# A change to a kernel

A Trainium2 kernel in raw Bass. Each change is traced through the code before it is run; then its result is given, and at the end why.

## The inputs

From the reference program:

~~~python
D_MODEL = 1024
BATCH = 1
SEQ = 256
DEPTH = 4
N_MIXERS = 3
HEAD_DIM = 64
N_HEADS = 12
MIX_WIDTH = N_HEADS * HEAD_DIM
N_MEM = 256
N_MEM_HEADS = 4
MEM_WIDTH = N_MEM_HEADS * HEAD_DIM
ROPE_DIM = HEAD_DIM // 4
ROPE_THETA = 500000.0
POS_OFFSET_RANGE = 8192
IDX_HEADS = 8
IDX_DIM = 64
TOPK_MAX = 256
QBLOCK_A = 64
DIL_PAIRS = ((128, 1), (512, 4), (2048, 16))
B_GROUP_HEADS = 4
B_V_DIM = MIX_WIDTH // B_GROUP_HEADS
MOBA_BLOCK = 256
MOBA_TOPK = 3
QBLOCK_C = 16
D_FF = -(-8 * D_MODEL // (3 * 256)) * 256
ALPHA = (2 * DEPTH) ** 0.25
BETA = (8 * DEPTH) ** -0.25
LN_EPS = 1e-5
WIDTH_A = 3 * MIX_WIDTH + IDX_HEADS * IDX_DIM + IDX_HEADS + IDX_DIM + MEM_WIDTH
WIDTH_BC = 3 * MIX_WIDTH + MEM_WIDTH
DEPTH_2 = 2
RW_HEADS = 8
RW_HEAD = 64
RW_DIM = RW_HEADS * RW_HEAD
RW_LORA_W = 64
RW_LORA_A = 64
RW_LORA_G = 128
RW_SPLITS = [RW_DIM, 2 * RW_DIM, 3 * RW_DIM, 3 * RW_DIM + RW_LORA_W,
             3 * RW_DIM + RW_LORA_W + RW_LORA_A]
SG_GROUPS = 4
SG_CHUNK = 128
def setup_inputs(seed=0):
    out = dict(first_inputs(seed))
    for name, value in second_inputs(seed + 1).items():
        if name != "x":
            out[name + "_2"] = value
    return out
def setup_inputs(seed=0):
    import zlib
    import numpy as np
    out = dict(_drawn_inputs(seed))
    spreads = {}
    factors = {'mem_ln_g': 8.0,
     'mem_ln_b': 5.239,
     'idx_kn_g': 6.04,
     'idx_kn_b': 8.0,
     'rw_w2_2': 8.0,
     'rw_a0_2': 2.786,
     'rw_k_k_2': 6.945,
     'rw_k_a_2': 4.851,
     'rw_gn_g_2': 8.0,
     'rw_gn_b_2': 8.0,
     'sg_ln_g_2': 8.0,
     'sg_ln_b_2': 8.0,
     'mla_q_norm_2': 8.0,
     'mla_kv_norm_2': 8.0,
     'moe_b_group_2': 8.0,
     'moe_b_expert_2': 8.0}
    for name, (base, spread) in spreads.items():
        noise = np.random.default_rng([zlib.crc32(name.encode()), seed]).standard_normal(out[name].shape)
        drawn = base * np.exp(spread * noise) if base else spread * noise
        out[name] = jnp.asarray(drawn.astype(out[name].dtype))
    for name, factor in factors.items():
        out[name] = (out[name] * factor).astype(out[name].dtype)
    return out
~~~

## The kernel

This version passes the check below. Parts that the changes do not touch are left out, as marked.

~~~python
import math
from contextlib import ExitStack, contextmanager
import numpy as np
import concourse.bass as bass
from concourse import mybir
ALU = mybir.AluOpType
ACT = mybir.ActivationFunctionType
AX = mybir.AxisListType
F32 = mybir.dt.float32
I32 = mybir.dt.int32
U32 = mybir.dt.uint32
P = 128
D = 1024
SEQ = 256
NT = SEQ // P
KD = D // P
MASKED = -1.0e30
TAKEN = -2.0e30
LN_EPS = 1e-5
DEPTH = 4
HEADS, DH = 12, 64
MIX = HEADS * DH
MEM_HEADS = 4
# ... lines 24 to 64 left out
SECOND_LAYERS = DEPTH_2
# ... lines 66 to 69 left out
FIRST_CHUNKS = (((2304, 512), (2816, 328), (0, 512), (512, 512), (1024, 512), (1536, 512), (2048, 256)), BC_CHUNKS, BC_CHUNKS)
# ... lines 71 to 124 left out
    def skip(self, k=1):
        self.n += k
    def next(self, k=1):
        self.n += k
        return self.value()
# ... lines 130 to 139 left out
def rounds(eng, count, per):
    first = {t: t.n for t in per}
# ... lines 142 to 151 left out
def build(nc, A, out):
    ctx = ExitStack()
    with ctx:
# ... lines 155 to 158 left out
        ring = ctx.enter_context(nc.sbuf_tensor("ring", [P, RING, SLOT], F32))
# ... lines 160 to 162 left out
        small = ctx.enter_context(nc.sbuf_tensor("small", [P, 128], F32))
# ... lines 164 to 177 left out
        xT = at(0, KD, SEQ)
        mixT = at(2048, KD, SEQ)
        memT = at(4096, KD, SEQ)
# ... lines 181 to 188 left out
        ATT = QKT + 21 * SEQ + NT * 512
# ... lines 190 to 201 left out
        ki2 = at(ATT, NT, 2, DH)
# ... lines 203 to 220 left out
        PAIR = GATE + 768
# ... lines 222 to 225 left out
        spreadT = at(PAIR + 2560, NT, P)
        pair_y = at(PAIR + 2816, D)
        gathering = at(PAIR + 3840, NT, P)
        gated = at(PAIR + 4096, NT, P)
        moe_sum = at(2048, NT, D)
# ... lines 231 to 278 left out
        bn = small[:, 32:56].rearrange("p (t f) -> p t f", t=NT)
        mean_var = small[:, 56:60].rearrange("p (t f) -> p t f", t=NT)
# ... lines 281 to 291 left out
        lin = psum("lin", 4)
        trp = psum("trp", 2)
        sco = psum("sco", 2)
# ... lines 295 to 297 left out
        proj_done = sem("proj_done")
# ... lines 299 to 307 left out
        pair_turned, pair_PT_done = sem("pair_turned"), sem("pair_PT_done")
# ... lines 309 to 311 left out
        unit_PT_done, unit_summed, unit_stored = sem("unit_PT_done"), sem("unit_summed"), sem("unit_stored")
# ... lines 313 to 317 left out
        pair_out, combined, y_added = sem("pair_out"), sem("combined"), sem("y_added")
# ... lines 319 to 335 left out
        dve_step = sem("dve_step")
        root_asked, root_done = sem("root_asked"), sem("root_done")
# ... lines 338 to 366 left out
        def _(sp):
# ... lines 368 to 380 left out
            def load_chunk(w, c, n, per=4):
                K = w.shape[0]
# ... lines 383 to 570 left out
        def _(pe):
# ... lines 572 to 583 left out
            t_y = Tally(y_added)
            t_taken = Tally(y_taken)
            t_selected, t_out = Tally(selected), Tally(pair_out)
# ... lines 587 to 590 left out
            pairs_done = [0]
# ... lines 592 to 599 left out
            def mm(o, lhsT, rhs, start=True, stop=True):
                return nc.tensor.matmul(o, lhsT, rhs, start=start, stop=stop)
# ... lines 602 to 665 left out
            def linear_chunk(srcT, K, n, after_each=None, fresh=False):
                kt = K // P
                per = min(4, kt)
                pair = 2 * (lin_items[0] % 2)
                lin_items[0] += 1
                if t_proj.due():
                    pe.wait_ge(proj_done, t_proj.value())
                for k0 in range(0, kt, per):
                    s = slot()
                    w = ring[:, s, 0:per * n].rearrange("p (k n) -> p k n", k=per)
                    for t in range(NT):
                        if fresh and (k0 == 0 or t == NT - 1):
                            await_transposes(0 if k0 else (3, 1)[t])
                        for k in range(per):
                            last = mm(lin[:, pair + t, 0:n], srcT[:, k0 + k, t * P:(t + 1) * P], w[:, k, :],
                                      start=k0 + k == 0, stop=k0 + k == kt - 1)
                        if t == NT - 1:
                            last.then_inc(slots_used, 1)
                        if after_each is not None:
                            after_each()
# ... lines 686 to 688 left out
            def next_memory_kv(between):
# ... lines 690 to 692 left out
                if t_proj.due():
                    pe.wait_ge(proj_done, t_proj.value())
# ... lines 695 to 703 left out
            def transposes(pieces, free_slots=0):
                b = tr_items[0] % 2
                tr_items[0] += 1
                if t_tr.due():
                    pe.wait_ge(tr_done, t_tr.value())
                for j, src in enumerate(pieces):
                    ins = nc.tensor.transpose(trp[0:src.free_size(), b, j * P:(j + 1) * P], src, ident[:, :])
                    if j == len(pieces) - 1:
                        ins.then_inc(tr_full, 1)
                    elif free_slots:
                        ins.then_inc(slots_used, 1)
                        free_slots -= 1
                assert not free_slots
# ... lines 717 to 745 left out
            def cross_values(h, layer):
                pe.wait_ge(pt_done, t_pt.next())
                for b in range(2):
                    if t_pv.due():
                        pe.wait_ge(pv_done, t_pv.value())
                    for k in range(NT):
                        if layer and h >= 2:
                            v = xa_late_v[:, k, 256 * (h - 2) + P * b:256 * (h - 2) + P * b + P]
                        else:
# ... lines 755 to 761 stand in the diff
                    j = base + i
                    parts, _, causal_pair = pairs[i]
# ... lines 764 to 774 left out
                def turn(i):
                    j = base + i
                    causal_pair = pairs[i][2]
                    for e in range(2):
                        pe.wait_ge(pair_exps, 2 * j + e + 1)
                        if i > 0:
                            pe.wait_ge(pair_PT_done, 2 * (j - 1) + e + 1)
# ... lines 782 to 786 left out
                def values(i):
                    j = base + i
                    _, v, causal_pair = pairs[i]
# ... lines 790 to 797 stand in the diff
                            c = turned_columns(k, causal_pair)
                            lo = at_column + SEQ - (c.stop - c.start)
                            for e in range(2):
                                last = mm(bank[64 * e:64 * e + 64, lo:at_column + SEQ], weights[e][k] if weights else ones[:, :],
                                          pair_PT[j % 2][:, e, c], start=k == 0, stop=k == NT - 1)
                    last.then_inc(pair_summed, 1)
# ... lines 804 to 817 stand in the diff
                def qk(qb, kb):
                    return [[(qkT[64 * e:64 * e + 64, qb, :], qkT[64 * e:64 * e + 64, kb, :])] for e in range(2)]
                def columns_of(source, lo):
                    return [[source[:, k, lo + 64 * e:lo + 64 * e + 64] for k in range(NT)] for e in range(2)]
                pairs = [(qk(b, 6 + b), columns_of(proj, 1536 + P * b), True) for b in range(HEADS // 2)]
                mem_pairs = [(qk(17 + b, 19 + b), columns_of(mkv, 256 + P * b), False) for b in range(MEM_HEADS // 2)]
                return pairs, mem_pairs
            def unit_scores():
                await_transposes()
                for n, (u, g) in enumerate(UNIT_ITEMS):
# ... lines 828 to 835 left out
                    yield
# ... lines 837 to 842 stand in the diff
                        last = nc.tensor.transpose(trp[:, e, to:to + P], unit_P[u][:, e, lo:lo + P], ident[:, :])
                    last.then_inc(unit_turned, 1)
            def unit_values(u, banks, proj):
                pe.wait_ge(unit_PT_done, 2 * u + 2)
                flat = banks.rearrange("p a b -> p (a b)")
                for j in range(4):
                    for k in range(NT):
                        c = turned_columns(k, True)
                        for e in range(2):
                            v = 1536 + 192 * (2 * u + e) + 64 * j
                            last = mm(flat[64 * e:64 * e + 64, SEQ * (j + 1) - (c.stop - c.start):SEQ * (j + 1)],
                                      proj[:, k, v:v + 64] if j < 3 else ones[:, :], unit_PT[:, e, c], start=k == 0, stop=k == NT - 1)
                last.then_inc(unit_summed, 1)
            def ffn(second_tile=None):
# ... lines 857 to 898 left out
                for u in range(FFN_UNITS):
# ... lines 900 to 903 left out
                    if u == 0:
                        pe.wait_ge(proj_done, t_proj.n + 2)
# ... lines 906 to 932 left out
            def linear_columns(srcT, chunks, between=None, inside=None, fresh=False):
                for c in range(chunks):
                    pair = 2 * (lin_items[0] % 2)
                    lin_items[0] += 1
                    if t_proj.due():
                        pe.wait_ge(proj_done, t_proj.value())
# ... lines 939 to 1115 left out
            def mla():
# ... lines 1117 to 1167 left out
                pairs = []
# ... lines 1169 to 1172 left out
                first = attend_pairs(pairs)
                output_linear(mixT, stored={b: (pair_stored, first + 1 + b) for b in range(KD)})
            def memory_attention(layer):
# ... lines 1176 to 1184 left out
                def first_scores():
                    pe.wait_ge(proj_done, t_proj.n + 1)
# ... lines 1187 to 1189 left out
                first = t_pv.n + 4
                for h in range(0, XA_HEADS, 2):
                    for n in range(2):
                        cross_turn(h + n)
                    if h == 0:
                        pe.wait_ge(proj_done, t_proj.n + 2)
# ... lines 1196 to 1200 left out
            def next_values():
# ... lines 1202 to 1204 left out
                if t_proj.due():
                    pe.wait_ge(proj_done, t_proj.value())
# ... lines 1207 to 1219 left out
            def moe(layer):
# ... lines 1221 to 1254 left out
                def expert_parts(k):
                    parts = []
                    for _ in range(TOGETHER):
# ... lines 1258 to 1261 left out
                def gather():
                    pe.wait_ge(selected, t_selected.next())
                    for half in range(2):
                        for k in range(4):
                            for t in range(NT):
                                last = mm(trp[:, banks[half], k * P:(k + 1) * P], moe_x[:, t, half, k, :], gathering[:, t, :],
                                          start=t == 0, stop=t == NT - 1)
# ... lines 1269 to 1274 stand in the diff
                        else:
                            for s in last_slots:
                                pe.wait_ge(slot_full[s], full[s].next(16))
                        for f in range(2):
                            for r, s in zip(expert_rows, last_slots):
                                wd = slot_rows(s).rearrange("p (k n) -> p k n", k=2)
                                ins = mm(lin[r, n, :], pair_hT[:, 2 + f, r], wd[:, f, n * 512:(n + 1) * 512], start=False, stop=f == 1)
                                if n + f == 2:
# ... lines 1283 to 1288 stand in the diff
                    last.then_inc(combined, 1)
                pe.wait_ge(x_ordered, layer + 1)
                gather()
                t_y.skip(NT)
                for i in range(ROUNDS):
# ... lines 1294 to 1303 left out
                    if i:
                        pe.wait_ge(pair_out, t_out.next())
# ... lines 1306 to 1319 left out
                    if i:
                        pe.wait_ge(y_added, t_y.next())
                        t_y.skip(1)
                    elif values_ahead(layer):
                        pe.wait_ge(proj_done, t_proj.n + 2)
# ... lines 1325 to 1343 left out
                    if i == 0:
                        pe.wait_ge(overflow_known, layer + 1)
# ... lines 1346 to 1355 stand in the diff
                            for slots, lo in (((0, 1), 0), ((2, 3), SEQ)):
                                for k in range(KD):
                                    wk = ring[:, slots[k // 4], :].rearrange("p (k n) -> p k n", k=4)
                                    last = mm(sco[:, 0, lo:lo + SEQ], wk[:, k % 4, f * P:(f + 1) * P], xT[:, k, :],
# ... lines 1360 to 1363 left out
                        for f in range(4):
                            wd = ring[:, 4 + f // 2, :].rearrange("p (k n) -> p k n", k=2)
                            for t in range(NT):
                                for n in range(2):
                                    last = mm(lin[:, 2 * t + n, :], rest_hT[:, f, t * P:(t + 1) * P], wd[:, f % 2, n * 512:(n + 1) * 512],
# ... lines 1369 to 1379 stand in the diff
                if t:
# ... lines 1381 to 1383 left out
            for layer in range(FIRST_LAYERS):
                kind = kind_of(layer)
                proj = projA if kind == 0 else projBC
                width = WIDTH_A if kind == 0 else WIDTH_BC
                widths = [n for _, n in FIRST_CHUNKS[kind]]
                if layer == 0:
                    memory_left = memory_columns()
                    for c, n in enumerate(widths[:3]):
                        linear_chunk(xT, D, n, (lambda: next(memory_left)) if c == 2 else None, c == 0)
# ... lines 1393 to 1395 left out
                    linear(memT, D, 512, True)
                else:
                    await_transposes()
                    linear_by_tile(xT, D, widths[:2], lambda: x_columns(1, 1))
                    linear_chunk(xT, D, widths[2])
                qm = width - MEM_HEADS * DH
                def memory_heads():
                    transposes([proj[:, t, qm + b * P:qm + (b + 1) * P] for b in range(2) for t in range(NT)])
                    transposes([mkv[:, t, b * P:(b + 1) * P] for b in range(2) for t in range(NT)])
                def sequence_head(b0):
                    transposes([proj[:, t, (b0 + b) * P:(b0 + b + 1) * P] for b in range(2) for t in range(NT)])
                def sequence_heads():
                    pe.wait_ge(rope_done, t_rope.next())
# ... lines 1409 to 1436 stand in the diff
                            for step in range(2):
# ... lines 1438 to 1445 left out
                            yield
                if kind == 0:
                    hold(2)
                    pe.wait_ge(rope_done, t_rope.next())
# ... lines 1450 to 1465 stand in the diff
                elif kind == 1:
                    linear_chunk(xT, D, widths[3])
                    for _ in sequence_heads():
                        pass
                    pe.wait_ge(proj_done, t_proj.n + 2)
                    memory_heads()
                    score_units()
                else:
# ... lines 1474 to 1480 stand in the diff
                pairs, mem_pairs = first_block_pairs(kind, proj)
                t_taken.skip(NT)
                if kind == 1:
                    hold(1)
# ... lines 1485 to 1492 stand in the diff
                else:
                    first = attend_pairs(mem_pairs + pairs, last_chunk)
                    output_linear(mixT, 0, order=(0, 1, 2, 3, 6, 7, 4, 5),
                                  stored={b: (pair_stored, first + 1 + (b + 2 if b < 6 else b - 6)) for b in range(KD)})
# ... lines 1497 to 1503 left out
            for layer in range(SECOND_LAYERS):
# ... lines 1505 to 1520 left out
                if layer + 1 < SECOND_LAYERS:
                    even_lin()
                    pe.wait_ge(y_added, t_y.n - 1)
# ... lines 1524 to 1530 left out
        def _(act):
# ... lines 1532 to 1540 left out
            pairs_done = [0]
# ... lines 1542 to 1545 left out
            def evacuate_chunks(K, chunks, dst):
                for lo, n in chunks:
                    act.wait_ge(slots_used, used.next(max(1, K // 512)))
                    pair = 2 * (lin_items[0] % 2)
                    lin_items[0] += 1
                    proj_items[0] += 1
                    nc.scalar.activation(dst[:, :, lo:lo + n], lin[:, pair:pair + 2, 0:n],
                                         ACT.Copy).then_inc(proj_done, 1)
# ... lines 1554 to 1567 left out
            def attend_pairs(kinds, between=None):
                base, count = pairs_done[0], len(kinds)
                pairs_done[0] += count
                def exps(i, e):
                    j, causal_pair = base + i, kinds[i]
                    act.wait_ge(pair_maxima, 2 * j + e + 1)
                    if not causal_pair and j >= 3:
                        act.wait_ge(pair_turned, 2 * (j - 3) + 2)
                    for t in range(NT):
                        c = logit_columns(t, causal_pair)
                        p = pair_P[j % 3][:, e, c]
                        last = nc.scalar.activation(p, p if causal_pair else logit_bank(j, e)[:, c], ACT.Exp, bias=pair_max[:, j % 3, e, t:t + 1],
                                                    scale=-1.0 if causal_pair else 1.0)
                    last.then_inc(pair_exps, 1)
                def turned(i, e):
                    j = base + i
                    act.wait_ge(pair_turned, 2 * j + e + 1)
                    if j >= 2:
                        act.wait_ge(pair_summed, j - 1)
                    n = turned_columns(NT - 1, kinds[i]).stop
                    nc.scalar.activation(pair_PT[j % 2][:, e, 0:n], trp[:, e, 0:n], ACT.Copy).then_inc(pair_PT_done, 1)
                for e in range(2):
                    exps(0, e)
                if between is not None:
                    between()
                for i in range(count):
                    for e in range(2):
                        if i + 1 < count:
                            exps(i + 1, e)
                        turned(i, e)
# ... lines 1598 to 1772 left out
            def moe(layer):
# ... lines 1774 to 1791 left out
                if values_ahead(layer):
                    even_lin()
                    act.wait_ge(slots_used, used.next(2))
                    act.wait_ge(y_added, NT)
                    lin_items[0] += 1
                    proj_items[0] += 1
                    nc.scalar.activation(kept_v, lin[:, 0:2, :], ACT.Copy).then_inc(proj_done, 1)
                for i in range(ROUNDS):
# ... lines 1800 to 1805 left out
                    nc.scalar.activation(spreadT.rearrange("p a b -> p (a b)"), trp[:, banks[1], 0:NT * P], ACT.Copy).then_inc(tr_done, 1)
                    if i + 1 < ROUNDS:
                        gathered()
                    if i == ROUNDS - 1:
                        act.wait_ge(lin_full, t_lin.next())
                        nc.scalar.activation(pair_y[:, 0:512], lin[:, 0, :], ACT.Copy).then_inc(pair_out, 1)
                        act.wait_ge(slots_used, used.next(2 * TOGETHER))
                        nc.scalar.activation(pair_y[:, 512:D], lin[:, 1, :], ACT.Copy).then_inc(pair_out, 1)
                        break
                    act.wait_ge(slots_used, used.next(2 * TOGETHER))
                    nc.scalar.activation(pair_y, lin[:, 0:2, :].rearrange("p a b -> p (a b)"), ACT.Copy).then_inc(pair_out, 1)
# ... lines 1817 to 1819 left out
                if values_ahead(layer):
                    act.wait_ge(proj_done, proj_items[0])
# ... lines 1822 to 1830 left out
            for layer in range(FIRST_LAYERS):
                kind = kind_of(layer)
                proj = projA if kind == 0 else projBC
                chunks = FIRST_CHUNKS[kind]
# ... lines 1835 to 1847 left out
                def sequence_heads(blocks=range(0, 12, 2)):
                    for b in blocks:
                        evacuate_transposes(qkT[:, b:b + 2, :], scale=DH ** -0.5 if b < 6 else 1.0)
                def last_chunk():
                    evacuate_chunks(D, chunks[-1:], proj)
                mem_pairs = [False] * (MEM_HEADS // 2)
                if kind == 0:
                    used.skip(1)
                    for b in (12, 14):
# ... lines 1857 to 1871 stand in the diff
                    evacuate_chunks(D, chunks[3:4], proj)
                    sequence_heads()
                    memory_heads()
                    unit_exponents(0)
                    evacuate_chunks(D, chunks[4:5], proj)
# ... lines 1877 to 1879 left out
                    attend_pairs(mem_pairs)
                    unit_turns(1)
# ... lines 1882 to 1890 stand in the diff
                columns(xT)
# ... lines 1892 to 1896 left out
                columns(xT)
            for layer in range(SECOND_LAYERS):
# ... lines 1899 to 1903 left out
                tile_columns(xT, 0)
# ... lines 1905 to 1919 left out
        def _(pool):
# ... lines 1921 to 1924 left out
            with rounds(pool, ROOTS // 2, {asked: 2}):
                for b in range(2):
                    pool.wait_ge(root_asked, asked.next())
                    nc.gpsimd.tensor_tensor(root_out[:, b, :], root_in[:, b, :], root_power, ALU.pow).then_inc(root_done, 1)
        @block.vector
        def _(dve):
# ... lines 1931 to 1938 left out
            t_root = Tally(root_done)
            t_gm, t_gm_done = Tally(gm_full), Tally(gm_done)
            t_y = Tally(y_added)
            t_taken = Tally(y_taken)
            t_combined, t_selection = Tally(combined), Tally(selection_used)
            root_items = [0]
            pairs_done = [0]
# ... lines 1946 to 1958 left out
            def ask_root(v, op, c, scale=None):
                b, n = root_items[0] % 2, v.shape[1]
                root_items[0] += 1
                if scale is None:
                    V.tensor_scalar(root_in[:, b, 0:n], v, c, None, op).then_inc(root_asked, 1)
                else:
                    V.tensor_scalar(root_in[:, b, 0:n], v, scale, c, ALU.mult, op).then_inc(root_asked, 1)
                return root_out[:, b, 0:n]
            def rsqrt(v, op, c):
                answer = ask_root(v, op, c)
                dve.wait_ge(root_done, t_root.next())
# ... lines 1970 to 1977 left out
            def scaled(rows, t, s, dst=None):
                dst = rows if dst is None else dst
                V.bn_aggr(mean_var[:, t, :], bn[:, t, :]).then_inc(dve_step, 1)
                dve.wait_ge(dve_step, t_step.next())
                rstd = ask_root(mean_var[:, t, 1:2], ALU.add, LN_EPS)
                V.scalar_tensor_tensor(dst[:, t, :], rows[:, t, :], mean_var[:, t, 0:1], ring[:, s, 0:D], ALU.subtract, ALU.mult).then_inc(dve_step, 1)
                dve.wait_ge(dve_step, t_step.next())
                dve.wait_ge(root_done, t_root.next())
# ... lines 1986 to 2045 left out
            def add_groups(u):
                dve.wait_ge(unit_exps, u + 1)
                first, second, third = [[unit_P[u][:, :, unit_columns(t, g)] for t in range(NT)] for g in range(3)]
# ... lines 2049 to 2055 left out
            def store_unit(u, banks):
# ... lines 2057 to 2060 left out
                V.tensor_tensor(mixT[:, 3 * u:3 * u + 3, :], flat[:, 0:3 * SEQ].rearrange("p (j q) -> p j q", j=3),
                                unit_rinv.unsqueeze(1).to_broadcast([P, 3, SEQ]), ALU.mult).then_inc(unit_stored, 1)
                dve.wait_ge(unit_stored, u + 1)
            def attend_pairs(masks, blocks, between=None):
                base, count = pairs_done[0], len(masks)
                pairs_done[0] += count
                def maxima(i):
                    j, mask = base + i, masks[i]
                    dve.wait_ge(pair_logits, j + 1)
                    if j >= 3:
                        dve.wait_ge(pair_turned, 2 * (j - 3) + 2)
                    for e in range(2):
                        if mask is None:
                            ins = V.tensor_reduce(pair_max[:, j % 3, e, :], logit_bank(j, e).rearrange("p (t k) -> p t k", t=NT), AX.X, ALU.max,
                                                  negate=True)
                        else:
                            for t in range(NT):
                                c = logit_columns(t, True)
                                ins = V.tensor_tensor_reduce(pair_P[j % 3][:, e, c], logit_bank(j, e)[:, c], mask[:, t, 0:P * (t + 1)], -1.0, -3 * MASKED,
                                                             ALU.add, ALU.min, pair_max[:, j % 3, e, t:t + 1])
                        ins.then_inc(pair_maxima, 1)
                def store(i):
                    j = base + i
                    bank = lin[:, 2 + j % 2, :]
                    dve.wait_ge(pair_summed, j + 1)
                    V.reciprocal(pair_rinv, bank[:, SEQ:2 * SEQ]).then_inc(dve_step, 1)
                    dve.wait_ge(dve_step, t_step.next())
# ... lines 2088 to 2096 stand in the diff
                    if i > 0:
                        store(i - 1)
                store(count - 1)
            def cross_attention():
                def maxima(h):
                    dve.wait_ge(logit_full, t_logit.next())
                    V.tensor_reduce(negmax[:, h % 2, :], sco[:, h % 2, :].rearrange("p (t k) -> p t k", t=NT), AX.X, ALU.max, negate=True).then_inc(smax_done, 1)
# ... lines 2104 to 2133 left out
            def select_keys():
                for t in range(NT):
# ... lines 2136 to 2140 left out
                    V.tensor_scalar(dsa_mask[:, t, :], idx_score[:, t, :], TAKEN, 1.0, ALU.is_equal, ALU.subtract).then_inc(dve_step, 1)
# ... lines 2142 to 2151 left out
            def centre_and_scale(v, sq, n, eps):
# ... lines 2153 to 2158 left out
                V.tensor_tensor(v, v, spread(s, n), ALU.subtract).then_inc(dve_step, 1)
# ... lines 2160 to 2168 left out
            def mixer_ab():
# ... lines 2170 to 2314 left out
                for t in range(NT):
# ... lines 2316 to 2365 left out
                    pairs = lambda a: a.rearrange("p (h o d) -> p h o d", o=2, d=64)
# ... lines 2367 to 2412 left out
            def route(layer):
# ... lines 2414 to 2425 left out
                for t in range(NT):
# ... lines 2427 to 2438 left out
                    V.tensor_tensor(router[:, t, 10:11], top8[:, t, 1:2], top8[:, t, 0:1], ALU.subtract).then_inc(vec_for_act, 1)
# ... lines 2440 to 2446 left out
                e2, total, norm, first, second = [router[:, :, c:c + 1] for c in (11, 9, 12, 13, 14)]
# ... lines 2448 to 2464 left out
            def gate_columns():
                first, second = [router[:, :, c:c + 1] for c in (13, 14)]
# ... lines 2467 to 2477 left out
            def moe(layer):
# ... lines 2479 to 2486 left out
                def add_combined():
                    for t in (1, 0):
                        dve.wait_ge(combined, t_combined.next())
                        dve.wait_ge(y_added, t_y.next())
                        V.tensor_tensor(moe_sum[:, t, :], moe_sum[:, t, :], lin[:, 2 * (1 - t):2 * (1 - t) + 2, :].rearrange("p a b -> p (a b)"),
                                        ALU.add).then_inc(y_added, 1)
# ... lines 2493 to 2496 left out
                for t in (1, 0):
                    V.tensor_scalar(moe_sum[:, t, :], x[:, t, :], ALPHA_2, None, ALU.mult).then_inc(y_added, 1)
# ... lines 2499 to 2513 left out
                for s in expert_slots(place[0], held_slots(layer)):
# ... lines 2515 to 2520 stand in the diff
                    for t in range(NT):
                        ins = V.scalar_tensor_tensor(late_gates[:, t, :], place_of[:, t, 0:EXPERTS], float(PLACES), gates[:, t, 0:EXPERTS], ALU.is_ge, ALU.mult)
                    ins.then_inc(rest_added[layer], 1)
                    with rounds(dve, EXPERTS, {t_rest_silu: 4, t_output: 1, t_added: 1}) as i:
# ... lines 2525 to 2529 left out
                        for t in range(NT):
                            ins = V.scalar_tensor_tensor(moe_sum[:, t, :], lin[:, 2 * t:2 * t + 2, :].rearrange("p a b -> p (a b)"),
                                                         late_gates[:, t, bass.ds(i, 1)], moe_sum[:, t, :], ALU.mult, ALU.add)
                        ins.then_inc(rest_added[layer], 1)
                    dve.wait_ge(rest_added[layer], t_added.next())
                if layer + 1 < SECOND_LAYERS:
                    passed(2)
# ... lines 2537 to 2566 stand in the diff
            V.memset(ones[:, :], 1.0).then_inc(dve_step, 1)
            dve.wait_ge(dve_step, t_step.next())
# ... lines 2569 to 2591 left out
            V.tensor_scalar(rope_tmp[:, 0, 0:32], rope_tmp[:, 0, 0:32], ROUND, None, ALU.subtract).then_inc(dve_step, 1)
# ... lines 2593 to 2600 left out
            for layer in range(FIRST_LAYERS):
                kind = kind_of(layer)
                proj = projA if kind == 0 else projBC
# ... lines 2604 to 2614 left out
                if kind == 0:
                    dve.wait_ge(proj_done, t_proj.next(kv_ahead + 2))
# ... lines 2617 to 2619 left out
                    for t in range(NT):
                        ki = proj[:, t, 2824:2888]
                        V.tensor_scalar(proj[:, t, 2816:2824], proj[:, t, 2816:2824], (IDX_HEADS * DH) ** -0.5, None, ALU.mult)
                        V.bn_stats(bn[:, t, 0:6], ki).then_inc(dve_step, 1)
                        dve.wait_ge(dve_step, t_step.next())
                        V.bn_aggr(mean_var[:, t, :], bn[:, t, 0:6]).then_inc(dve_step, 1)
                        dve.wait_ge(dve_step, t_step.next())
                        rstd = rsqrt(mean_var[:, t, 1:2], ALU.add, LN_EPS)
                        V.scalar_tensor_tensor(ki, ki, mean_var[:, t, 0:1], ring[:, s, 0:DH], ALU.subtract, ALU.mult).then_inc(dve_step, 1)
                        dve.wait_ge(dve_step, t_step.next())
                        V.scalar_tensor_tensor(ki, ki, rstd, ring[:, s, DH:2 * DH], ALU.mult, ALU.add).then_inc(dve_step, 1)
# ... lines 2631 to 2640 left out
                    dve.wait_ge(proj_done, t_proj.next(3 + 1 - kv_ahead))
# ... lines 2642 to 2644 left out
                else:
                    dve.wait_ge(proj_done, t_proj.next(kv_ahead + 3))
# ... lines 2647 to 2704 left out
~~~

## The check

Each version is built for the chip and then run in the instruction-level simulator with its race detector on. The run must end, and the outputs must be finite and agree with the reference within bounds. A version can fail by a data race, a semaphore race, a deadlock, NaN or inf, wrong values, a read of memory that it has not written, or a refusal by the build. The simulator fills memory that was never written with NaN and refuses most reads of bytes that still belong to an earlier tile. The race detector takes semaphore waits and drains, with what follows from them, as order. Queue order serves between TensorE's matmuls and transposes, except in the row-tile case below; on another engine it does not order a compute instruction's write after an earlier compute instruction's read, whatever the distance. It also counts as data races, when nothing orders them, two engines on one PSUM bank and 32-partition quadrant, reads included; two matmuls from different row tiles of one tiling mode into one bank and quadrant; and two Pool instructions in which different Q7 cores both read or both write the same 16 partitions, the cores being counted from each operand's start partition. A wait on an engine's compute instruction covers its earlier compute instructions. Most reads of SBUF or PSUM bytes last written under another tensor's name are refused, padding included.

## Change 1, to the kernel above

~~~diff
--- before.py
+++ after.py
@@ -755,7 +755,7 @@
                             v = xa_v[:, k, 256 * h + P * b:256 * h + P * b + P]
                         last = mm(cross_bank(h, b), v, PT[:, h % 2, k, :], start=k == 0, stop=k == NT - 1)
                     last.then_inc(pv_full, 1)
-            def attend_pairs(pairs, between=None, banks_free=None):
+            def attend_pairs(pairs, between=None, behind_logits=None, banks_free=None, behind_turns=None):
                 base, count = pairs_done[0], len(pairs)
                 pairs_done[0] += count
                 def logits(i):
@@ -790,8 +790,10 @@
                     pe.wait_ge(pair_PT_done, 2 * j + 2)
                     if j >= 2:
                         pe.wait_ge(pair_stored, j - 1)
-                    if i == 0 and banks_free is not None:
-                        banks_free()
+                    if i == 0:
+                        pe.wait_ge(proj_done, t_proj.n + 2)
+                        if banks_free is not None:
+                            banks_free()
                     bank = lin[:, 2 + j % 2, :]
                     for at_column, weights in ((0, v), (SEQ, None)):
                         for k in range(NT):
@@ -804,14 +806,18 @@
                 logits(0)
                 if between is not None:
                     between()
-                pe.wait_ge(proj_done, t_proj.n + 2)
+                pe.wait_ge(proj_done, t_proj.n + (1 if between is not None else 2))
                 logits(1)
+                if behind_logits is not None:
+                    behind_logits()
                 for i in range(count):
                     turn(i)
                     if i + 2 < count:
                         logits(i + 2)
                     if i > 0:
                         values(i - 1)
+                if behind_turns is not None:
+                    behind_turns()
                 values(count - 1)
                 return base
             def first_block_pairs(kind, proj):
@@ -837,6 +843,8 @@
             def turn_unit(u):
                 pe.wait_ge(unit_added, u + 1)
                 for e in range(2):
+                    if u:
+                        pe.wait_ge(pair_PT_done, 2 * pairs_done[0] + e - 1)
                     for t, k in key_blocks(True):
                         lo = unit_columns(t, 0).start + k * P
                         to = turned_columns(k, True).stop - SEQ + t * P
@@ -1269,6 +1277,7 @@
                         last.then_inc(tr_full, 1)
                 def last_outputs():
                     last_slots = [next(next_slot) for _ in range(TOGETHER)]
+                    unread(4)
                     for n in range(2):
                         if n == 0:
                             pe.wait_ge(first_half_loaded, 16 * TOGETHER * (layer + 1))
@@ -1283,6 +1292,18 @@
                                     ins.then_inc(slots_used, 1)
                         if n == 0:
                             ins.then_inc(lin_full, 1)
+                            unread(1)
+                            pe.wait_ge(pair_out, t_out.next())
+                            combine_half(0)
+                        unread(1)
+                def unread(n):
+                    for _ in range(n):
+                        mm(sco[:, 0, :], memT[:, 0, 0:P], memT[:, 0:2, :].rearrange("p a b -> p (a b)"))
+                def combine_half(n):
+                    if n == 0:
+                        pe.wait_ge(y_added, t_y.n)
+                    for t in (1, 0):
+                        mm(lin[:, 2 * (1 - t) + n, :], spreadT[:, t, :], pair_y[:, n * 512:(n + 1) * 512]).then_inc(combined, 1)
                 def combine(t):
                     for n in range(2):
                         last = mm(lin[:, 2 * (1 - t) + n, :], spreadT[:, t, :], pair_y[:, n * 512:(n + 1) * 512])
@@ -1346,10 +1367,10 @@
                         overflow = pe.value_load(ints[0:1, 16 + layer:17 + layer], min_val=0, max_val=1)
                 tr_items[0] += 4 * ROUNDS
                 t_tr.skip(4 * ROUNDS)
-                pe.wait_ge(pair_out, t_out.next(2))
+                pe.wait_ge(pair_out, t_out.next())
                 t_loaded, t_hidden, t_added = Tally(rest_loaded[layer]), Tally(rest_hidden[layer]), Tally(rest_added[layer])
                 with pe.If(overflow):
-                    pe.wait_ge(y_added, t_y.n)
+                    pe.wait_ge(y_added, t_y.n + 2)
                     with rounds(pe, EXPERTS, {t_loaded: 96, t_hidden: 4, t_added: 1}):
                         pe.wait_ge(rest_loaded[layer], t_loaded.next(96))
                         for f in range(4):
@@ -1369,11 +1390,7 @@
                                               start=f == 0, stop=f == 3)
                         last.then_inc(rest_output[layer], 1)
                     pe.wait_ge(rest_added[layer], t_added.next())
-                for n in range(2):
-                    if n == 0:
-                        pe.wait_ge(y_added, t_y.n)
-                    for t in (1, 0):
-                        mm(lin[:, 2 * (1 - t) + n, :], spreadT[:, t, :], pair_y[:, n * 512:(n + 1) * 512]).then_inc(combined, 1)
+                combine_half(1)
                 t_y.skip(2 * NT)
             pe.wait_ge(x_loaded, 16 * 2)
             for t in range(NT):
@@ -1409,28 +1426,36 @@
                     for b0 in range(0, 12, 2):
                         sequence_head(b0)
                         yield
+                def heads_behind_first():
+                    yield
+                    for _ in range(3):
+                        next(heads_left)
+                        yield
                 def memory_heads_inside():
+                    next(scores_left)
                     yield
                     pe.wait_ge(proj_done, memory_ready)
                     memory_heads()
                     yield
                 def heads_inside():
                     pe.wait_ge(rope_done, t_rope.next())
-                    sequence_head(0)
-                    sequence_head(2)
-                    yield
+                    for b0 in (0, 4):
+                        sequence_head(b0)
+                        sequence_head(b0 + 2)
+                        yield
                     pe.wait_ge(proj_done, memory_ready)
                     memory_heads()
                     yield
-                    for b0 in (4, 8):
-                        sequence_head(b0)
-                        sequence_head(b0 + 2)
-                        yield
+                    sequence_head(8)
+                    sequence_head(10)
+                    yield
                 def score_units():
                     scores_left = unit_scores()
                     linear_chunk(xT, D, widths[4], lambda: next(scores_left))
                     linear_chunk(xT, D, widths[5], lambda: next(scores_left, None))
                 def index_scores():
+                    transposes([ki2[:, t, :, :].rearrange("p a d -> p (a d)") for t in range(NT)])
+                    yield
                     await_transposes()
                     for t in range(NT):
                         for h in range(0, IDX_HEADS, 4):
@@ -1450,16 +1475,14 @@
                     for b0 in range(0, 4, 2):
                         transposes([proj[:, t, 2304 + (b0 + b) * P:2304 + (b0 + b + 1) * P] for b in range(2) for t in range(NT)],
                                    1 if b0 == 0 else 0)
-                    transposes([ki2[:, t, :, :].rearrange("p a d -> p (a d)") for t in range(NT)])
                     memory_ready = t_proj.n + 2
                     scores_left = index_scores()
-                    linear_chunk(xT, D, widths[3], lambda: next(scores_left, None))
+                    linear_chunk(xT, D, widths[3], lambda: next(scores_left))
                     memory_left = memory_heads_inside()
                     linear_chunk(xT, D, widths[4], lambda: next(memory_left, None))
-                    linear_chunk(xT, D, widths[5])
                     heads_left = sequence_heads()
-                    for _ in range(3):
-                        next(heads_left)
+                    first_heads = heads_behind_first()
+                    linear_chunk(xT, D, widths[5], lambda: next(first_heads))
                     linear_chunk(xT, D, widths[6], lambda: next(heads_left, None))
                     pe.wait_ge(dots_done, t_dots.n + 2)
                     last_chunk = None
@@ -1474,7 +1497,8 @@
                     linear_chunk(xT, D, widths[3])
                     memory_ready = t_proj.n + 2
                     heads_left = heads_inside()
-                    linear_chunk(xT, D, widths[4], lambda: next(heads_left))
+                    next(heads_left)
+                    linear_chunk(xT, D, widths[4], lambda: next(heads_left, None))
                     def last_chunk():
                         linear_chunk(xT, D, widths[5])
                 await_transposes()
@@ -1485,8 +1509,8 @@
                     turn_unit(0)
                     pe.wait_ge(proj_done, t_proj.n + 2)
                     pe.wait_ge(unit_masked, len(UNIT_ITEMS))
-                    first = attend_pairs(mem_pairs, lambda: unit_values(0, lin[:, 2:4, :], proj), lambda: pe.wait_ge(unit_stored, 1))
-                    turn_unit(1)
+                    first = attend_pairs(mem_pairs, behind_logits=lambda: unit_values(0, lin[:, 2:4, :], proj),
+                                         banks_free=lambda: pe.wait_ge(unit_stored, 1), behind_turns=lambda: turn_unit(1))
                     unit_values(1, sco[:, :, :], proj)
                     output_linear(mixT, 1, order=UNIT_ORDER, placed=UNIT_ORDER, loads=3,
                                   stored={b: (unit_stored, b // 3 + 1) if b < 6 else (pair_stored, first + b - 5) for b in range(KD)})
@@ -1857,15 +1881,18 @@
                         evacuate_transposes(qkT[:, b:b + 2, :])
                     evacuate_transposes(qkT[:, 16:17, :])
                     for n in range(NT * IDX_HEADS // 2):
+                        if n == 6:
+                            evacuate_chunks(D, chunks[3:4], proj)
                         act.wait_ge(dots_full, t_dots.next())
                         if t_added.due():
                             act.wait_ge(score_added, t_added.value())
                         nc.scalar.activation(idx_relu[:, n % 2, :, :].rearrange("p o k -> p (o k)"), sco[:, n % 2, :],
                                              ACT.Relu).then_inc(dots_done, 1)
-                    evacuate_chunks(D, chunks[3:4], proj)
                     memory_heads()
-                    evacuate_chunks(D, chunks[4:6], proj)
-                    sequence_heads()
+                    evacuate_chunks(D, chunks[4:5], proj)
+                    sequence_heads((0, 2, 4))
+                    evacuate_chunks(D, chunks[5:6], proj)
+                    sequence_heads((6, 8, 10))
                     last_chunk()
                     attend_pairs(mem_pairs + [True] * (HEADS // 2))
                 elif kind == 1:
@@ -1882,9 +1909,9 @@
                     used.skip(1)
                 else:
                     evacuate_chunks(D, chunks[3:4], proj)
-                    sequence_heads((0, 2))
+                    sequence_heads((0, 2, 4, 6))
                     memory_heads()
-                    sequence_heads((4, 6, 8, 10))
+                    sequence_heads((8, 10))
                     evacuate_chunks(D, chunks[4:5], proj)
                     attend_pairs(mem_pairs + [True] * (HEADS // 2), last_chunk)
                 used.skip(4 + 1)
@@ -2088,9 +2115,9 @@
                     V.tensor_tensor(mixT[:, blocks[i], :], bank[:, 0:SEQ], pair_rinv, ALU.mult).then_inc(pair_stored, 1)
                     dve.wait_ge(pair_stored, j + 1)
                 maxima(0)
+                maxima(1)
                 if between is not None:
                     between()
-                maxima(1)
                 for i in range(count):
                     if i + 2 < count:
                         maxima(i + 2)
@@ -2515,6 +2542,16 @@
                     if s < RING:
                         ring_fill[s] += 16
                 place[0] += ROUNDS * PIECES
+                def half_added(t, h):
+                    dve.wait_ge(combined, t_combined.next())
+                    dve.wait_ge(y_added, t_y.next())
+                    half = moe_sum[:, t, h * 512:(h + 1) * 512]
+                    V.tensor_tensor(half, half, lin[:, 2 * (1 - t) + h, :], ALU.add).then_inc(y_added, 1)
+                def half_measured(t, h):
+                    V.bn_stats(bn[:, t, h * 6:h * 6 + 6], moe_sum[:, t, h * 512:(h + 1) * 512]).then_inc(dve_step, 1)
+                    dve.wait_ge(dve_step, t_step.next())
+                for t in (1, 0):
+                    half_added(t, 0)
                 t_rest_silu, t_output, t_added = Tally(rest_silu[layer]), Tally(rest_output[layer]), Tally(rest_added[layer])
                 with dve.If(overflow):
                     dve.wait_ge(y_added, t_y.n + 2)
@@ -2537,30 +2574,32 @@
                     dve.wait_ge(act_for_vec, t_act.next())
                 s = own_slot(2)
                 rstd = {}
-                for h in range(2):
+                dve.wait_ge(y_added, t_y.n + 2)
+                for t in (1, 0):
+                    half_measured(t, 0)
+                for t in (1, 0):
+                    half_added(t, 1)
+                    dve.wait_ge(y_added, t_y.n + 2)
+                    half_measured(t, 1)
+                    V.bn_aggr(mean_var[:, t, :], bn[:, t, :]).then_inc(dve_step, 1)
+                    dve.wait_ge(dve_step, t_step.next())
+                    rstd[t] = ask_root(mean_var[:, t, 1:2], ALU.add, LN_EPS)
+                t_y.skip(2)
+                def centred(t):
+                    V.scalar_tensor_tensor(x[:, t, :], moe_sum[:, t, :], mean_var[:, t, 0:1], ring[:, s, 0:D],
+                                           ALU.subtract, ALU.mult).then_inc(dve_step, 1)
+                    dve.wait_ge(dve_step, t_step.next())
+                if layer + 1 < SECOND_LAYERS:
                     for t in (1, 0):
-                        dve.wait_ge(combined, t_combined.next())
-                        dve.wait_ge(y_added, t_y.next())
-                        half = moe_sum[:, t, h * 512:(h + 1) * 512]
-                        V.tensor_tensor(half, half, lin[:, 2 * (1 - t) + h, :], ALU.add).then_inc(y_added, 1)
-                        dve.wait_ge(y_added, t_y.n + 2)
-                        V.bn_stats(bn[:, t, h * 6:h * 6 + 6], half).then_inc(dve_step, 1)
-                        dve.wait_ge(dve_step, t_step.next())
-                        if h == 1:
-                            V.bn_aggr(mean_var[:, t, :], bn[:, t, :]).then_inc(dve_step, 1)
-                            dve.wait_ge(dve_step, t_step.next())
-                            rstd[t] = ask_root(mean_var[:, t, 1:2], ALU.add, LN_EPS)
-                t_y.skip(2)
-                for t in (1, 0):
-                    ins = V.scalar_tensor_tensor(x[:, t, :], moe_sum[:, t, :], mean_var[:, t, 0:1], ring[:, s, 0:D], ALU.subtract, ALU.mult)
-                ins.then_inc(dve_step, 1)
-                dve.wait_ge(dve_step, t_step.next())
-                dve.wait_ge(root_done, t_root.next(2 if layer + 1 < SECOND_LAYERS else 1))
-                if layer + 1 < SECOND_LAYERS:
+                        centred(t)
+                    dve.wait_ge(root_done, t_root.next(2))
                     for t in range(NT):
                         V.scalar_tensor_tensor(x[:, t, :], x[:, t, :], rstd[t], ring[:, s, D:2 * D], ALU.mult, ALU.add).then_inc(ln_done, 1)
                 else:
+                    centred(1)
+                    dve.wait_ge(root_done, t_root.next())
                     V.scalar_tensor_tensor(x[:, 1, :], x[:, 1, :], rstd[1], ring[:, s, D:2 * D], ALU.mult, ALU.add).then_inc(ln_done, 1)
+                    centred(0)
                     dve.wait_ge(root_done, t_root.next())
                     for lo in (0, 512):
                         V.scalar_tensor_tensor(x[:, 0, lo:lo + 512], x[:, 0, lo:lo + 512], rstd[0], ring[:, s, D + lo:D + lo + 512], ALU.mult, ALU.add).then_inc(ln_done, 1)
~~~

### Trace

1. Hunks in order.
 - PE `attend_pairs`: new callbacks. The wait before `logits(1)` becomes `t_proj.n + 1` when `between` is given; `t_proj.n + 2` is added in the first `values`.
 - `turn_unit`: waits on `pair_PT_done` for u = 1.
 - MoE on PE: `unread` matmuls into `sco[:, 0, :]`, `combine_half(0)` moved inside `last_outputs`, and the overflow wait raised to `t_y.n + 2`.
 - PE kind 0: ki2 transposes, index scores and heads move between chunks. Kind 2: heads move. Kind 1: `unit_values(0)` follows `logits(1)`, and `turn_unit(1)` precedes the last `values`.
 - ACT: evacuation orders follow.
 - DVE: `maxima(1)` before `between`; in the MoE tail the additions of half 0 move ahead of the overflow If.

2. Kind 0, chunk 3. `linear_chunk` has kt = 8 and per = 4, so two k0 trips times two tiles gives four `after_each` calls. `index_scores` now yields once after the ki2 transposes and then once per (t, h) group, four groups of two dots. Chunk 3 consumes the transposes and three groups, i.e. six dots. `memory_heads_inside` takes the fourth group at chunk 4's first call. ACT evacuates ki2 (`qkT[:, 16:17, :]`), dots 0 to 5, chunk 3 at n == 6, then dots 6 and 7. The chunk's slot increment is issued before the last `after_each`, so it waits on nothing later. `await_transposes()` after the first yield still covers ki2. Orders agree.

3. Chunks 4 to 6. Chunk 4's calls are: scores, memory heads, exhausted, exhausted (default None). ACT's order is dots, `memory_heads()`, chunk 4. Chunk 5's calls: empty, then heads 0, 2, 4; exactly four yields for four undefaulted `next`s, so no StopIteration. ACT does 0, 2, 4, then chunk 5, then 6, 8, 10, then the last chunk; chunk 6 gives 6, 8, 10, None. Could the rope wait inside chunk 5 hang? Chunks 2, 3 and 4 cover columns 0 to 1535, and DVE waits `t_proj.next(3 + 1 - kv_ahead)`, the third of those; ACT evacuates chunk 4 before those heads. Chunk 5 holds values and is not needed by the rope. It closes.

4. Kind 2. The first `next` issues heads 0 and 2 after rope; chunk 4's calls give 4/6, memory, 8/10, None. ACT's order is (0, 2, 4, 6), memory, (8, 10), chunk 4. DVE needs three chunks for rope, issued and evacuated before. No cycle.

5. `t_proj.n + 1`: with m chunks issued and n lagging by two, it means all but the last are evacuated. `linear_chunk` alternates `pair = 2 * (lin_items[0] % 2)`, and `values` uses `lin[:, 2 + j % 2, :]`. If the last chunk sits in banks 2 and 3, `logits(1)` in the other banks is safe, and `values(0)` now waits for n + 2. `logit_bank` and the parity at layer start are left out. Kind 2's list shows chunks 0 to 5, six of them, so an even start puts the last in pair 2. Nothing printed contradicts that; this remains the least closed point. ACT runs `exps(0)` and then evacuates, and needs nothing from `logits(1)` first.

6. Kind 1. `logits(0)`, wait n + 2, `logits(1)`, `unit_values(0)` into lin 2:4. DVE runs `maxima(0)`, `maxima(1)`, then `between`; the order matches. Does `turn(0)` overwrite trp before `turn_unit(0)` is copied? `unit_values(0)` waits `unit_PT_done` at 2 beforehand, so it does not. `values(0)` still waits `unit_stored` 1 through `banks_free`.

7. `turn_unit(1)` before the last `values`. `pairs_done[0]` already includes this call's count T. Copy e of pair T-1 is increment 2(T-1) + e + 1 = 2T + e - 1, exactly the new wait. ACT does that copy in its last `turned` without needing the last `values` of this pair. Could DVE's `unit_added` 2 lie behind `store(count - 1)`, which needs those values? That would be a cycle; the DVE call order is left out, so it cannot be charged.

8. `unread`. Output is [128, 512] in one bank, lhsT [128, 128], rhs 512 columns of memT: legal. Reader conflict on sco bank 0? The matmuls after it read `pair_hT` columns 2 and 3 with only weight waits inside `last_outputs`, so the hidden activations must have been waited for before the call, and their PSUM reads are over if they came from sco. memT's range is 4096 to 6143 of the work area, apart from `moe_sum` at 2048 to 4095; other overlays of it are left out. The result is discarded and each write is start=True.

9. `combine_half(0)` on PE. It waits the first `pair_out`, ACT's copy of lin bank 0, and `y_added` at `t_y.n`. Each round from i = 1 adds `next()` plus `skip(1)`, so with an initial NT the last round's n is 2 + 2(ROUNDS - 1): all earlier combine additions, freeing bank 2. It writes banks 0 and 2 while the second half accumulates in bank 1. The Trainium skill on PSUM states that a start clears accumulation bits of its own bank only, so bank 1's sum survives. spreadT was copied on ACT before `pair_out`.

10. `combine_half(1)` writes banks 1 and 3. Bank 1's ACT read is covered by the second `pair_out`; bank 3's DVE read by step 9's `y_added`. With overflow, PE waits `t_y.n + 2`, which is the two half additions reading banks 0 and 2, before overwriting lin, and later waits `rest_added`. DVE performs those additions before its If, so no cycle.

11. DVE tail. Let Y be `y_added` after the first two half additions; n = Y - 2. Overflow waits n + 2 = Y, ordering the read-modify-write. `half_added(1, 1)` waits Y - 1 and makes Y + 1; the next wait n + 2 = Y + 1 is right; t = 0 ends at Y + 2, and `skip(2)` lands there. `combined` keeps the order t1, t0, t1, t0. bn statistics of half 0 are taken after the overflow additions, so they are not stale. `centred` waits `dve_step` before the scale; the last layer takes root answers one at a time, in asking order 1, 0.

12. Forecast: no fault follows from the printed lines. The riskiest new access is the combine into bank 0 between the halves, closed by `pe.wait_ge(pair_out, t_out.next())`; the left-out bank parity and DVE unit order hold the residual doubt, towards a race or a hang. The version should pass.

Verdict before the run: it passes the check (chance of passing: 73 in 100).

### Result

The version passed the check.

## Why change 1 passed

A near version failed with a data race:

~~~text
PsumBankConflict: PSUM bank conflict (core 0): PE WRITE(lin) and the earlier DVE READ(lin) both use PSUM bank 2, partitions 0-31, and nothing orders them: the earlier instruction is DVE instruction #1195 and engine PE is only synchronized with DVE instructions through #1194.
Prior Instruction I-14047 : DVE TensorTensor wait:S[y_added]>=14 out=[dt.float32@arena_set+2048:[[25600, 128], [1, 1024]]] in=[dt.float32@arena_set+2048:[[25600, 128], [1, 1024]], dt.float32@lin_set+1024:[[2048, 128], [1, 1024]]] op=AluOpType.add  update:S[y_added]++1
[cut]
~~~

From that version to this one:

~~~diff
--- before.py
+++ after.py
@@ -1301,4 +1301,6 @@
                         mm(sco[:, 0, :], memT[:, 0, 0:P], memT[:, 0:2, :].rearrange("p a b -> p (a b)"))
                 def combine_half(n):
+                    if n == 0:
+                        pe.wait_ge(y_added, t_y.n)
                     for t in (1, 0):
                         mm(lin[:, 2 * (1 - t) + n, :], spreadT[:, t, :], pair_y[:, n * 512:(n + 1) * 512]).then_inc(combined, 1)
~~~

The easiest place to break is `combine_half(0)`, now issued inside `last_outputs`. It writes lin bank 0 for tile 1 and bank 2 for tile 0. DVE's last ordinary combine, `add_combined`, reads `lin[:, 2 * (1 - t):2 * (1 - t) + 2, :]`: banks 0 and 1 for tile 1, then banks 2 and 3 for tile 0.

Inside the round loop PE executes `pe.wait_ge(y_added, t_y.next())` and then only `t_y.skip(1)`. So it has waited for the tile 1 addition, while the tile 0 addition is counted but not awaited. `pe.wait_ge(pair_out, t_out.next())` covers ACT's copy of bank 0 and says nothing of DVE.

The line that holds is `pe.wait_ge(y_added, t_y.n)` under `if n == 0`. The near version lacks exactly this wait and its `if`. Its message names PE's write of bank 2 against a DVE addition whose input starts at `lin_set+1024`, which is bank 2. That addition waits for `y_added` 14, so it raises the count to 16, while PE is synchronized only through the DVE instruction before it. The rule, from the check and from the Trainium skill on PSUM: two engines may not touch one bank and quadrant unordered.

On a chip. No chip run of this version is shown, and a pass in the simulator leaves that open.

The trace in hindsight. The forecast was right. Step 9 decided it: it quotes the `y_added` wait at `t_y.n` and counts 2 + 2(ROUNDS - 1), so that "all earlier combine additions" have ended, "freeing bank 2". The message's 14 does not contradict that count: the addition ends at 16, an even number as the formula gives, but `ROUNDS` is not printed and the formula counts from the layer's start, so the value itself cannot be recounted. 

Step 12 names the `pair_out` wait as the closing line. That wait does close ACT's read of bank 0; the conflict the near run shows is closed by the `y_added` wait of step 9.

Steps 5, 7 and 8 rested on left-out lines: the bank parity, DVE's unit order, and the readers of sco and overlays of memT. The passing run settles these for the simulator: no race, no cycle.

To carry over. When a PSUM write is moved earlier, check for each bank it writes that the last reader on every other engine has been awaited. A tally that was advanced with `skip` may have counted a reader without waiting for it.
